# A change to a kernel

A Trainium2 kernel in Tile. Each change is traced through the code before it is run; then its result is given, and at the end why.

## The inputs

From the reference program:

~~~python
D_MODEL = 1024
BATCH = 1
SEQ = 256
DEPTH = 2
DEC_BATCH = 8
DEC_SEQ = 8
PAST_LEN = 2048
PAGE_SIZE = 128
MIX_W = D_MODEL
SSM_W = MIX_W // 2
SSM_P = 16
SSM_G = SSM_W // SSM_P
SSM_N = 64
ATTN_W = MIX_W - SSM_W
HEAD_DIM = 64
N_HEADS = ATTN_W // HEAD_DIM
N_KV = 2
GRP = N_HEADS // N_KV
KV_W = N_KV * HEAD_DIM
IN_W = SSM_W + ATTN_W + 2 * KV_W
WINDOW = 128
D_FF = 2816
PLE_DIM = 256
EPS = 1e-6
NEG_INF = -1e30
DT_MIN = 1e-3
DT_MAX = 1e-1
kernel_name = 'hymba_s5_swa_sink_macaron_step'
F32 = jnp.float32
_drawn_inputs = setup_inputs
def setup_inputs(seed: int = 0) -> dict:
    key = jax.random.key(seed)
    ks = iter(jax.random.split(key, 48))
    def nrm(shape, scale=1.0):
        return jax.random.normal(next(ks), shape, F32) * scale
    def gain(shape):
        return 1.0 + nrm(shape, 0.05)
    L = DEPTH
    inp = {}
    inp['x_prompt'] = nrm((BATCH, SEQ, D_MODEL))
    inp['x_sample'] = nrm((DEC_BATCH, DEC_SEQ, D_MODEL))
    inp['cache_k'] = nrm((L, DEC_BATCH, WINDOW, N_KV, HEAD_DIM))
    inp['cache_v'] = nrm((L, DEC_BATCH, WINDOW, N_KV, HEAD_DIM))
    inp['state_ssm_re'] = nrm((L, DEC_BATCH, SSM_G, SSM_N), 0.5)
    inp['state_ssm_im'] = nrm((L, DEC_BATCH, SSM_G, SSM_N), 0.5)
    inp['p_prompt'] = nrm((L, BATCH, SEQ, PLE_DIM))
    inp['p_sample'] = nrm((L, DEC_BATCH, DEC_SEQ, PLE_DIM))
    inp['ffn1_norm'] = gain((L, D_MODEL))
    inp['ffn1_w_gate'] = nrm((L, D_MODEL, D_FF), D_MODEL ** -0.5)
    inp['ffn1_w_up'] = nrm((L, D_MODEL, D_FF), D_MODEL ** -0.5)
    inp['ffn1_w_down'] = nrm((L, D_FF, D_MODEL), D_FF ** -0.5)
    inp['mix_norm'] = gain((L, D_MODEL))
    inp['w_in'] = nrm((L, D_MODEL, IN_W), D_MODEL ** -0.5)
    inp['ssm_lam_re'] = -0.5 + nrm((L, SSM_G, SSM_N), 0.01)
    inp['ssm_lam_im'] = jnp.pi * jnp.arange(SSM_N, dtype=F32) + nrm((L, SSM_G, SSM_N), 0.01)
    inp['ssm_log_dt'] = jax.random.uniform(next(ks), (L, SSM_G), F32, math.log(DT_MIN), math.log(DT_MAX))
    inp['ssm_b_re'] = nrm((L, SSM_G, SSM_N, SSM_P), (2 * SSM_P) ** -0.5)
    inp['ssm_b_im'] = nrm((L, SSM_G, SSM_N, SSM_P), (2 * SSM_P) ** -0.5)
    inp['ssm_c_re'] = nrm((L, SSM_G, SSM_P, SSM_N), (2 * SSM_N) ** -0.5)
    inp['ssm_c_im'] = nrm((L, SSM_G, SSM_P, SSM_N), (2 * SSM_N) ** -0.5)
    inp['ssm_d'] = nrm((L, SSM_W))
    inp['ssm_w_glu'] = nrm((L, SSM_W, SSM_W), SSM_W ** -0.5)
    inp['ssm_out_norm'] = gain((L, SSM_W))
    inp['attn_sinks'] = nrm((L, N_HEADS), 0.5)
    inp['attn_out_norm'] = gain((L, ATTN_W))
    inp['w_out'] = nrm((L, MIX_W, D_MODEL), MIX_W ** -0.5)
    inp['ffn2_norm'] = gain((L, D_MODEL))
    inp['ffn2_w_gate'] = nrm((L, D_MODEL, D_FF), D_MODEL ** -0.5)
    inp['ffn2_w_up'] = nrm((L, D_MODEL, D_FF), D_MODEL ** -0.5)
    inp['ffn2_w_down'] = nrm((L, D_FF, D_MODEL), D_FF ** -0.5)
    inp['ple_norm'] = gain((L, D_MODEL))
    inp['ple_w_gate'] = nrm((L, D_MODEL, D_MODEL), D_MODEL ** -0.5)
    inp['ple_w_proj'] = nrm((L, PLE_DIM, D_MODEL), PLE_DIM ** -0.5)
    inp['final_norm'] = gain((D_MODEL,))
    return inp
def setup_inputs(seed=0):
    import zlib
    import numpy as np
    out = dict(_drawn_inputs(seed))
    spreads = {}
    factors = {'ssm_lam_re': 17.569, 'attn_sinks': 3.283, 'ffn2_norm': 3.256, 'ple_norm': 32.742}
    for name, (base, spread) in spreads.items():
        noise = np.random.default_rng([zlib.crc32(name.encode()), seed]).standard_normal(out[name].shape)
        drawn = base * np.exp(spread * noise) if base else spread * noise
        out[name] = __import__('jax').numpy.asarray(drawn.astype(out[name].dtype))
    for name, factor in factors.items():
        out[name] = (out[name] * factor).astype(out[name].dtype)
    return out
~~~

## The kernel

This version passes the check below. Parts that the changes do not touch are left out, as marked.

~~~python
import math
from contextlib import ExitStack, nullcontext
import numpy as np
import concourse.bass as bass
import concourse.mybir as mybir
from concourse._compat import with_exitstack
from concourse.masks import make_identity
F32 = mybir.dt.float32
F32R = mybir.dt.float32r
AF = mybir.ActivationFunctionType
OP = mybir.AluOpType
AX = mybir.AxisListType
PSUM = bass.MemoryType.PSUM
DRAM = bass.MemoryType.DRAM
L = 2
P = 128
T = 320
TP = 256
D = 1024
KD = 8
FF = 22
HALVES = ((0, 12), (12, 22))
EPS = 1e-6
NC = 40
G = 32
NPRM = 44
SN = 107
STAT = (0, 107, 213)
PF = 2
WB = 4
MIXSEQ = 'w0 q0 p2 p3 u p8 e p9 v p4 i0 s0 p5 i1 r0 t0 s1 f0 x p6 i2 r1 w1 m0 f1 s2 p7 i3 r2 t1 m1 y0 f2 s3 z0 r3 y0 t2 m2 f3 z1 y0 w2 y1 m3 s4 z2 y1 f4 s5 y1 t3 w3 z3 m4 f5 y2 y2 z4 y2 y3 m5 y3 y3 a z5 z6 g0 g1 A0 n z7 A1 A2 S0 S1 S2 A3 S3'
ABUFS = {"s": 2, "p": 2, "qs": 1, "kc": 1, "vc": 1, "sx": 2, "pj": 1}
PBUFS = {"pa": 2, "pt": 3, "pc": 2, "po": 1}
KCUT = 7
NB = 32
NWARM = 14
LATER = 18
FAFTER = (5, 3, 4)
MAFTER = 2
PAFTER = 1
WTAG = ('pt', 'pt', 'pc', 'pc', 'po', 'pt', 'pc', 'pc')
@with_exitstack
def hybrid_step_kernel(ctx: ExitStack, tc, I, O):
    nc = tc.nc
    V, S, PE, PO = nc.vector, nc.scalar, nc.tensor, nc.gpsimd
    cpool = ctx.enter_context(tc.tile_pool(name="const", bufs=1))
    xpool = ctx.enter_context(tc.tile_pool(name="xres", bufs=1))
    wpool = ctx.enter_context(tc.tile_pool(name="wts", bufs=3))
    big = ctx.enter_context(tc.tile_pool(name="big", bufs=10))
    tab = ctx.enter_context(tc.tile_pool(name="tab", bufs=5))
    aux = ctx.enter_context(tc.tile_pool(name="aux", bufs=1))
    sm = ctx.enter_context(tc.tile_pool(name="small", bufs=1))
    pp_ = ctx.enter_context(tc.tile_pool(name="psum", bufs=1, space=PSUM))
    dram = ctx.enter_context(tc.tile_pool(name="scr", bufs=1, space=DRAM))
    uid = [0]
    def nm(s):
        uid[0] += 1
        return f"{s}_{uid[0]}"
    def bigt(shape, dt=F32):
        return big.tile(shape, dt, name=nm("big"), tag="big")
    def auxt(tag, shape):
        return aux.tile(shape, F32, name=nm(tag), tag=tag, bufs=ABUFS[tag])
    def pst(tag):
        return pp_.tile([P, 512], F32, name=nm(tag), tag=tag, bufs=PBUFS[tag])
    def pct():
        return pst("pc")[:, :T]
    def cp(out, in_):
        S.activation(out, in_, AF.Copy)
    xa = xpool.tile([P, 8, T], F32, name="xa")
    x = [xa[:, m, :] for m in range(8)]
    prm = cpool.tile([P, L * NPRM + 8], F32, name="prm")
    first = [wpool.tile([P, 1024], F32, name=nm("wr"), tag="wr", bufs=4) for _ in range(2)]
# ... lines 73 to 77 left out
        for raw, src in zip(first, firstw):
            headdma.append(nc.sync.dma_start(raw[:, 256 * q : 256 * q + 256],
                                             src[:, 256 * q : 256 * q + 256]).ins)
    zf = sm.tile([P, T], F32, name="zf", tag="ft", bufs=3)
    V.memset(zf, 0.0)
    zr_ = sm.tile([P, T], F32R, name="zr", tag="ft", bufs=3)
# ... lines 84 to 87 left out
    ident = cpool.tile([P, P], F32, name="ident")
    make_identity(nc, ident)
    ones = cpool.tile([P, 1], F32, name="ones")
    PO.memset(ones, 1.0)
    mhalf = cpool.tile([SN, 3], F32, name="mhalf")
    PO.memset(mhalf, -0.5)
    econ = cpool.tile([P, G], F32, name="econ")
    PO.memset(econ, math.e)
    maskp = cpool.tile([P, 384], F32, name="maskp")
    masks = cpool.tile([P, 384], F32, name="masks")
    sinkp = cpool.tile([P, L, 8], F32, name="sinkp")
    sinks = cpool.tile([P, L], F32, name="sinks")
    warm = cpool.tile([P, 1], F32, name="warm")
    S.activation(warm, ones, AF.Copy)
    GF1, GMIX, GF2, GPLE, GSSM, GATT, GDD = 0, 8, 16, 24, 32, 36, 40
    def gcol(l, off, m):
        c = l * NPRM + off + m
        return prm[:, c : c + 1]
# ... lines 106 to 135 left out
    lastdma = []
    def step(side):
        if side is not None:
            with tc.issue_after(lastwl[-1]), tc.issue_after(lastpool[-1]), tc.issue_after(lastdma[-1]):
                next(side, None)
    def wsplit(h, lo, raw, c):
        S.activation(h[:, c], raw[:, c], AF.Copy)
        lastwl.append(V.tensor_tensor(lo[:, c], raw[:, c], h[:, c].bitcast(F32),
                                      op=OP.subtract).ins)
    def wfetch():
        nxt = next(wsrc, None)
        if nxt is None:
            return
        src, n = nxt
        raw = wpool.tile([P, 1024], F32, name=nm("wr"), tag="wr", bufs=4)
        lastdma.append(nc.sync.dma_start(raw[:, :n], src).ins)
        h = wpool.tile([P, 1024], F32R, name=nm("wh"), tag="wh", bufs=WB)
        lo = wpool.tile([P, 1024], F32R, name=nm("wl"), tag="wl", bufs=WB)
        wsplit(h, lo, raw, slice(0, n))
        wready.append((h, lo))
    def wtake():
        while len(wready) < PF + 1:
            k = len(wready)
            wfetch()
            if len(wready) == k:
                break
        return wready.pop(0)
    waiting, held = [], []
    def mm3(ps, h, lo, off, pairs, start, stop):
        n = len(pairs)
        for k, (xh, xl) in enumerate(pairs):
            c = slice((off + k) * P, (off + k + 1) * P)
            with tc.issue_after(held[0]) if held else nullcontext():
                PE.matmul(ps, h[:, c], xh, start=start and k == 0, stop=False)
                PE.matmul(ps, h[:, c], xl, start=False, stop=False)
                mm = PE.matmul(ps, lo[:, c], xh, start=False, stop=stop and k == n - 1)
            if held:
                held[1] -= 3
# ... lines 174 to 180 left out
    class Norm:
        def __init__(self, nb, gain, split=True, pre=1.0):
            self.nb, self.gain, self.split, self.pre = nb, gain, split, pre
            self.acc = None
            self.sums = []
            self.h, self.l = [], []
        def add(self, m, src):
            if self.split:
                self.cut(m, src)
            self.stat(src, last=not self.split and m == self.nb - 1)
        def stat(self, src, mul=None, add=None, last=False):
            first = self.acc is None
            if first:
                self.acc = sm.tile([P, T], F32, name=nm("acc"), tag="acc", bufs=2)
            sq = self.acc if first else sm.tile([P, T], F32, name=nm("sq"), tag="sq", bufs=2)
            if mul is None:
                S.activation(sq, src, AF.Square, scale=self.pre)
            else:
                mul.tensor_tensor(sq, src, src, op=OP.mult)
            if last:
                self.sums.append(sq)
            elif not first:
                (add or V).tensor_tensor(self.acc, self.acc, sq, op=OP.add)
        def cut(self, m, src, scaled=None):
            if m % 4 == 0:
                self.h.append(bigt([P, 4, T], F32R))
                self.l.append(bigt([P, 4, T], F32R))
            h, lo = self.h[m // 4][:, m % 4, :], self.l[m // 4][:, m % 4, :]
            g = self.gain(m)
            if scaled is None:
                S.activation(h, src, AF.Copy, scale=g)
                V.scalar_tensor_tensor(lo, src, g, h.bitcast(F32), op0=OP.mult, op1=OP.subtract)
            else:
                V.scalar_tensor_tensor(src, src, g, scaled, op0=OP.mult, op1=OP.mult)
                S.activation(h, src, AF.Copy)
                V.tensor_tensor(lo, src, h.bitcast(F32), op=OP.subtract)
        def pairs(self):
            return [
                (self.h[m // 4][:, m % 4, :], self.l[m // 4][:, m % 4, :])
                for m in range(self.nb)
            ]
        def finish(self, then=None, hold=0):
            ps = pst("pa")
            for c, t0 in enumerate(STAT):
                sums = [self.acc] + self.sums
                for i, a in enumerate(sums):
                    mm = PE.matmul(ps[:SN, c : c + 1], a[:, t0 : t0 + SN], ones, start=i == 0,
                              stop=i == len(sums) - 1)
            ms = sm.tile([SN, 3], F32, name=nm("ms"), tag="ms", bufs=2)
            V.tensor_scalar(ms, ps[:SN, :3], 1.0 / (self.nb * P), EPS, op0=OP.mult, op1=OP.add)
            r4 = sm.tile([SN, 3], F32, name=nm("r4"), tag="r4", bufs=2)
            lastpool.append(PO.tensor_tensor(r4, ms, mhalf, op=OP.pow).ins)
            if then is None:
                return self.spread(r4)
            def later():
                pr = self.spread(r4)
                r = sm.tile([P, T], F32, name=nm("r"), tag="r", bufs=2)
                if self.pre == 1.0:
                    V.tensor_copy(r, pr)
                else:
                    V.tensor_scalar(r, pr, self.pre, None, op0=OP.mult)
                then(r)
            waiting.append([hold or LATER, later])
            if hold:
                held[:] = [mm.ins, hold]
        def spread(self, r4):
            pr = pst("pa")
            for c, t0 in enumerate(STAT):
                PE.transpose(pr[:, t0 : t0 + SN], r4[:, c : c + 1].to_broadcast([SN, P]),
                             ident[:SN, :SN])
            return pr[:, :T]
    def ffn(l, idx, pre, post, side=None, after=3, head=False):
# ... lines 253 to 255 left out
        def got(v):
            nonlocal r
            r = v
        if after < 5:
            S.activation(warm, pre.acc[:, 0:1], AF.Silu)
        for hi_, (m0, m1) in enumerate(HALVES):
            at = []
            def act(m, pg, pu):
                t = sm.tile([P, T], F32, name=nm("ft"), tag="ft", bufs=3)
                V.tensor_tensor(t, pg, r, op=OP.mult)
                S.activation(t, t, AF.Silu)
                a = sm.tile([P, T], F32, name=nm("fa"), tag="fa", bufs=2)
                V.tensor_tensor(a, pu, t, op=OP.mult)
                if (m - m0) % 2 == 0:
                    at.append(bigt([P, 2, 2, T], F32R))
                h, lo = at[-1][:, m % 2, 0, :], at[-1][:, m % 2, 1, :]
                S.activation(h, a, AF.Copy)
                V.tensor_tensor(lo, a, h.bitcast(F32), op=OP.subtract)
                step(side)
# ... lines 275 to 307 left out
            for mo in range(8):
# ... lines 309 to 313 left out
                t = sm.tile([P, T], F32, name=nm("fd"), tag="ft", bufs=3)
# ... lines 315 to 319 left out
    wb_d = [dram.tile([4, P, 1024], F32, name=f"wbd{l}") for l in range(L)]
    wc_d = [dram.tile([4, P, 1024], F32, name=f"wcd{l}") for l in range(L)]
    kt_d = [dram.tile([512, 240], F32, name=f"ktd{l}") for l in range(L)]
    tt_d = [dram.tile([P, 4096], F32, name=f"ttd{l}") for l in range(L)]
    gtab = []
    TWO_PI = 2.0 * math.pi
# ... lines 326 to 328 left out
    MAGIC = 12582912.0
    def st(name, shape=(P, G), bufs=1):
        return sm.tile(list(shape), F32, name=nm(name), tag=name, bufs=bufs)
    def cmul(orr, oi, ar, ai, br, bi, shape):
        t1 = st("cm1", (P, 4, G))
        t2 = st("cm2", (P, 4, G))
        n = shape[1]
        V.tensor_tensor(t1[:, :n], ar, br, op=OP.mult)
        V.tensor_tensor(t2[:, :n], ai, bi, op=OP.mult)
        V.tensor_tensor(orr, t1[:, :n], t2[:, :n], op=OP.subtract)
        t3 = st("cm3", (P, 4, G))
        t4 = st("cm4", (P, 4, G))
        V.tensor_tensor(t3[:, :n], ar, bi, op=OP.mult)
        V.tensor_tensor(t4[:, :n], ai, br, op=OP.mult)
        V.tensor_tensor(oi, t3[:, :n], t4[:, :n], op=OP.add)
    def powers(pr, pi):
        PO.memset(pr[:, 0, :], 1.0)
        PO.memset(pi[:, 0, :], 0.0)
        for m in (1, 2, 4):
            shp = [P, m, G]
            cmul(pr[:, m + 1 : 2 * m + 1, :], pi[:, m + 1 : 2 * m + 1, :],
                 pr[:, m : m + 1, :].to_broadcast(shp), pi[:, m : m + 1, :].to_broadcast(shp),
                 pr[:, 1 : m + 1, :], pi[:, 1 : m + 1, :], shp)
    def prep(l):
        yield
        lam = st("lam", (P, 3, G))
        nc.sync.dma_start(lam, I["lam"][l])
        lr, li, ld = lam[:, 0], lam[:, 1], lam[:, 2]
        bt = auxt("kc", [P, 2, G, 16])
        nc.sync.dma_start(bt, I["bt"][l])
        ct = auxt("vc", [P, 2, G, 16])
        nc.sync.dma_start(ct, I["ct"][l])
        pr, pi = st("pwr", (P, 9, G)), st("pwi", (P, 9, G))
        dt = st("dt")
        PO.tensor_tensor(dt, econ, ld, op=OP.pow)
        zr, zi = st("zr"), st("zi")
        PO.tensor_tensor(zr, lr, dt, op=OP.mult)
        PO.tensor_tensor(zi, li, dt, op=OP.mult)
        er = st("er")
        PO.tensor_tensor(er, econ, zr, op=OP.pow)
        yield
        if l == 0:
            zt = auxt("sx", [P, 4, 112])
# ... lines 372 to 385 left out
        V.tensor_scalar(zi, zi, 0.5, None, op0=OP.mult)
        h2 = st("h2")
        V.tensor_tensor(h2, zi, zi, op=OP.mult)
# ... lines 389 to 393 left out
        V.scalar_tensor_tensor(sn, sn, 1.0, zi, op0=OP.add, op1=OP.mult)
# ... lines 395 to 397 left out
        V.tensor_scalar(cs, cs, 1.0, None, op0=OP.add)
        t = st("pt")
        V.tensor_tensor(t, sn, sn, op=OP.mult)
# ... lines 401 to 404 left out
        V.scalar_tensor_tensor(us, sn, 2.0, cs, op0=OP.mult, op1=OP.mult)
# ... lines 406 to 425 left out
        V.tensor_tensor(t, uc, uc, op=OP.mult)
        V.tensor_tensor(er, us, us, op=OP.mult)
        V.tensor_tensor(t, t, er, op=OP.add)
# ... lines 429 to 450 left out
        am = st("am")
        V.tensor_scalar(am, pr[:, 1, :], -1.0, None, op0=OP.add)
        den, d2 = st("den"), st("d2")
        V.tensor_tensor(den, lr, lr, op=OP.mult)
        V.tensor_tensor(d2, li, li, op=OP.mult)
        V.tensor_tensor(den, den, d2, op=OP.add)
        V.reciprocal(den, den)
        qr, qi, q2 = st("qr"), st("qi"), st("q2")
        V.tensor_tensor(qr, am, lr, op=OP.mult)
        V.tensor_tensor(q2, pi[:, 1, :], li, op=OP.mult)
        V.tensor_tensor(qr, qr, q2, op=OP.add)
        V.tensor_tensor(qr, qr, den, op=OP.mult)
        V.tensor_tensor(qi, pi[:, 1, :], lr, op=OP.mult)
        V.tensor_tensor(q2, am, li, op=OP.mult)
        V.tensor_tensor(qi, qi, q2, op=OP.subtract)
        V.tensor_tensor(qi, qi, den, op=OP.mult)
        shb = [P, G, 16]
        bb = auxt("sx", [P, 2, G, 16])
        tb = auxt("s", [P, G, 16])
        qrb, qib = qr.unsqueeze(2).to_broadcast(shb), qi.unsqueeze(2).to_broadcast(shb)
        V.tensor_tensor(bb[:, 0], bt[:, 0], qrb, op=OP.mult)
        V.tensor_tensor(tb, bt[:, 1], qib, op=OP.mult)
        V.tensor_tensor(bb[:, 0], bb[:, 0], tb, op=OP.subtract)
        V.tensor_tensor(bb[:, 1], bt[:, 1], qrb, op=OP.mult)
        V.tensor_tensor(tb, bt[:, 0], qib, op=OP.mult)
        V.tensor_tensor(bb[:, 1], bb[:, 1], tb, op=OP.add)
        qb = auxt("sx", [P, 1088])
        bst = qb[:, 0:512].rearrange("p (g c) -> p g c", c=16)
        V.tensor_copy(bst[0:64], bb[0:64, 0])
        V.tensor_copy(bst[64:128], bb[64:128, 1])
        yield
        q = qb[:, 512:1088].rearrange("p (t k g) -> p t k g", t=2, k=9)
        prr, pir = st("prr", (P, 8, G)), st("pir", (P, 8, G))
        for k in range(8):
            cp(prr[:, 7 - k], pr[:, k])
            cp(pir[:, 7 - k], pi[:, k])
        V.tensor_copy(q[0:64, 0, 0:8], prr[0:64])
        V.tensor_copy(q[64:128, 0, 0:8], pir[64:128])
        V.tensor_scalar(q[0:64, 1, 0:8], pir[0:64], -1.0, None, op0=OP.mult)
        V.tensor_copy(q[64:128, 1, 0:8], prr[64:128])
        yield
        for gb in range(4):
            es = []
            for hf in range(2):
                gs = slice(gb * 8 + hf * 4, gb * 8 + hf * 4 + 4)
                e = auxt("s", [P, 4, 8, 16])
                e2 = auxt("p", [P, 4, 8, 16])
                sh = [P, 4, 8, 16]
                for i, o in ((0, e), (1, e2)):
                    V.tensor_tensor(
                        o,
                        q[:, i, 0:8, gs].rearrange("p k g -> p g k").unsqueeze(3).to_broadcast(sh),
                        bb[:, i, gs, :].unsqueeze(2).to_broadcast(sh), op=OP.mult)
                V.tensor_tensor(e, e, e2, op=OP.add)
                es.append(e)
            yield
            for hf in range(2):
                wst = auxt("p", [P, 4, P])
                pw = pst("pa")
                for g in range(4):
                    PE.transpose(pw[:, g * P : (g + 1) * P],
                                 es[hf][:, g].rearrange("p k q -> p (k q)"), ident)
                cp(wst, pw.rearrange("p (g c) -> p g c", g=4))
                nc.sync.dma_start(wb_d[l][gb][:, hf * 512 : hf * 512 + 512],
                                  wst.rearrange("p g c -> p (g c)"))
            yield
        qc = q
        V.tensor_copy(qc[0:64, 0], pr[0:64])
        V.tensor_scalar(qc[64:128, 0], pi[64:128], -1.0, None, op0=OP.mult)
        V.tensor_scalar(qc[0:64, 1], pi[0:64], -1.0, None, op0=OP.mult)
        V.tensor_scalar(qc[64:128, 1], pr[64:128], -1.0, None, op0=OP.mult)
        ktd = kt_d[l][:, 112:].rearrange("(p b q j) c -> j b p q c", b=2, q=4, j=4)
        pk = None
        for gb in range(4):
            cas = []
            for hf in range(2):
                gs = slice(gb * 8 + hf * 4, gb * 8 + hf * 4 + 4)
                ca = auxt("s", [P, 4, 9, 16])
                c2 = auxt("p", [P, 4, 9, 16])
                sh = [P, 4, 9, 16]
                for i, o in ((0, ca), (1, c2)):
                    V.tensor_tensor(
# ... lines 533 to 551 left out
            if gb % 2 == 1:
                if gb == 1:
                    kt2 = auxt("kc", [P, 2, 512])
                kt = kt2[:, gb // 2]
                cp(kt, pk)
                for j in range(4):
                    p0 = j * 32 + (j % 2) * 16
                    nc.sync.dma_start(ktd[j, gb // 2],
                                      kt[p0 : p0 + 16].rearrange("p (q c) -> p q c", c=P))
            yield
        src = kt_d[l].rearrange("(p g) c -> p g c", g=G)
        for i in range(8):
            dst = tt_d[l][i * 16 : i * 16 + 16, :].rearrange("p (g c) -> p g c", c=P)
            PO.dma_start(dst, src[:, :, (7 - i) * 16 : (7 - i) * 16 + P])
            if i % 4 == 3:
                yield
    def mix(l, pre, post):
        xs = pre.pairs()
        rr = []
        pend = []
        groups = [0]
        tabs = {}
        ud = dram.tile([4 * P, 8, NC], F32, name=f"ud{l}")
        def load(kind, gb):
            t = tabs[kind, gb] = tab.tile([P, 8, P], F32, name=nm(kind), tag="tab")
            src = {"wb": wb_d[l][gb], "wc": wc_d[l][gb], "tt": tt_d[l][:, gb * 1024 : (gb + 1) * 1024]}
            nc.sync.dma_start(t.rearrange("p g c -> p (g c)"), src[kind])
        for gb in range(4):
            load("wb", gb)
        u2 = bigt([P, 4, 8, NC])
        U = bigt([P, G, NC])
        Vt = bigt([P, G, NC])
        qT = bigt([P, 4, T])
        kv = []
        def proj(m):
            h, lo = wtake()
            ps = pct() if m in (0, 1, 4, 5, 6, 7) else pst("pt")[:, :T]
            mm3(ps, h, lo, 0, xs, True, True)
            pend.append((m, ps))
            groups[0] += 1
            if groups[0] == MAFTER:
                pre.finish(rr.append)
            drain()
        def proj2(m):
            w = [wtake(), wtake()]
            ps = [pct(), pct()]
            for k0, k1 in ((0, KCUT), (KCUT, 8)):
                for p, (wh, wl) in zip(ps, w):
                    mm3(p, wh, wl, k0, xs[k0:k1], k0 == 0, k1 == 8)
            pend.extend(((m, ps[0]), (m + 1, ps[1])))
            groups[0] += 2
            if groups[0] == MAFTER:
                pre.finish(rr.append)
            drain()
        def drain(need=None):
            if need is not None and not rr and any(m == need for m, _ in pend):
                waiting.pop(0)[1]()
            while rr and pend:
                evac(*pend.pop(0))
        def evac(m, ps):
            r = rr[0]
            if m < 4:
                V.tensor_tensor(u2[:, m].rearrange("p j c -> p c j"),
                                ps.rearrange("p (c j) -> p c j", j=8),
                                r.rearrange("p (c j) -> p c j", j=8), op=OP.mult)
            elif m < 8:
                V.tensor_tensor(qT[:, m - 4, :], ps, r, op=OP.mult)
            else:
                t = sm.tile([P, T], F32, name=nm("kv"), tag=f"kv{m}", bufs=1)
                V.tensor_tensor(t, ps, r, op=OP.mult)
                PO.dma_start(O["kvT"][l, m - 8], t)
                kv.append(t)
        behind = []
        def shuffle(k):
            for gb in range(4):
                drain(gb)
                nc.sync.dma_start(ud[gb * P : gb * P + P], u2[:, gb])
            src = ud.rearrange("(g p) j c -> j p g c", p=16)
            for j in range(8):
                nc.sync.dma_start(U[j * 16 : j * 16 + 16], src[j])
        def chunk_in(gb):
            pv = pst("pa")
            for g in range(8):
                for e in range(0, P, 64):
                    mm = PE.matmul(pv[e : e + 64, g * NC : (g + 1) * NC],
                                   tabs["wb", gb][:, g, e : e + 64], U[:, gb * 8 + g, :],
                                   start=True, stop=True)
            behind[:] = [mm.ins]
            cp(Vt[:, gb * 8 : gb * 8 + 8, :], pv[:, : 8 * NC].rearrange("p (g c) -> p g c", g=8))
        gr, gi, ect, est, dec = gtab[l]
        H = bigt([P, G, NC])
        fin = st("fin", (P, G, 9))
        h0 = st("h0", (P, G, 8))
        nc.sync.dma_start(h0, I["h0"][l])
        PO.memset(H[:, :, 0:1], 0.0)
        S.activation(H[:, :, NB:NC], h0, AF.Copy)
        def rotate(gb):
            gs = slice(gb * 8, gb * 8 + 8)
            v = Vt[:, gs, 0:NB]
            c, z = ect[:, gs], est[:, gs]
            tg = auxt("s", [P, 3, 8, NB])
            t, w, g = tg[:, 0], tg[:, 1], tg[:, 2]
            def turn(src):
                V.tensor_tensor(t, src, c, op=OP.mult)
                V.tensor_tensor(w[0:64], src[64:128], z[64:128], op=OP.mult)
                V.tensor_tensor(w[64:128], src[0:64], z[0:64], op=OP.mult)
            turn(v)
            V.tensor_tensor(t, t, w, op=OP.subtract)
            V.tensor_tensor_scan(g.rearrange("p g c -> p (g c)"),
                                 dec[:, gs].rearrange("p g c -> p (g c)"),
                                 t.rearrange("p g c -> p (g c)"), 0.0, OP.mult, OP.add)
            turn(g)
            V.tensor_tensor(H[:, gs, 1:NB], t[:, :, 0 : NB - 1], w[:, :, 0 : NB - 1], op=OP.add)
            V.tensor_tensor(fin[:, gs, 8:9], t[:, :, NB - 1 : NB], w[:, :, NB - 1 : NB], op=OP.add)
        kct = auxt("kc", [P, 8, P])
        nc.sync.dma_start(kct, I["kc"][l])
        vct = auxt("vc", [P, 8, P])
        nc.sync.dma_start(vct, I["vc"][l])
        ya = bigt([P, 4, T])
        vtok = sm.tile([P, 3, P], F32, name=nm("vtok"), tag="vtok", bufs=1)
        qs = auxt("qs", [P, 8, 2, 32])
        hold = {}
        def attn_setup():
            kT, vT = kv
            hold["kT"] = kT
            pv = pst("pt")
            for c, t0 in enumerate((0, P, T - P)):
                PE.transpose(pv[:, c * P : (c + 1) * P], vT[:, t0 : t0 + P], ident)
            cp(vtok, pv[:, : 3 * P].rearrange("p (c d) -> p c d", c=3))
            PO.memset(qs, 0.0)
        def sample_q():
            for kvh in range(2):
                pz = slice(kvh * 64, kvh * 64 + 64)
                cp(qs[pz, :, kvh, :].rearrange("p b (m i) -> p m b i", m=4),
                   qT[pz, :, TP:T].rearrange("p m (b i) -> p m b i", i=8))
        class Prompt:
            def __init__(self, m):
                self.m = m
            def scores(self):
                m, kT = self.m, hold["kT"]
                s = self.s = auxt("s", [P, 2, 386])
                PO.tensor_copy(s[:, :, 0:386:385],
                               sinkp[:, l, 2 * m : 2 * m + 2].unsqueeze(2).to_broadcast([P, 2, 2]))
                for k in range(2):
                    pz = slice(k * 64, k * 64 + 64)
                    ps = pst("pt")
                    PE.matmul(ps[:, 0:256], qT[pz, m, P : 2 * P], kT[pz, 0:256],
                              start=True, stop=True)
                    PE.matmul(ps[:, 256:384], qT[pz, m, 0:P], kT[pz, 0:P], start=True, stop=True)
                    V.scalar_tensor_tensor(s[:, k, 1:385], ps[:, 0:384], 0.125, maskp,
                                           op0=OP.mult, op1=OP.add)
                mneg = sm.tile([P, 2, 2], F32, name=nm("mneg"), tag="mneg", bufs=2)
                dn = sm.tile([P, 2, 2, 2], F32, name=nm("dn"), tag="dn", bufs=2)
# ... lines 705 to 713 left out
            def flip(self):
                pt = self.pt = auxt("p", [P, 6, P])
                for n in (1, 0):
                    pp = pst("pt")
                    for kb in range(n + 1):
                        for k in range(2):
                            c = kb * 2 + k
                            r0 = (1 if n else 257) + kb * P
                            PE.transpose(pp[:, c * P : (c + 1) * P], self.s[:, k, r0 : r0 + P], ident)
                    w = 2 * (n + 1)
                    cp(pt[:, 2 * n : 2 * n + w], pp[:, : w * P].rearrange("p (c q) -> p c q", c=w))
            def mix(self):
                po = pst("po")
                for n in (1, 0):
                    for kb in range(n + 1):
                        for k in range(2):
                            PE.matmul(po[k * 64 : k * 64 + 64, n * P : (n + 1) * P],
                                      vtok[:, kb, k * 64 : k * 64 + 64],
                                      self.pt[:, 2 * n + kb * 2 + k, :], start=kb == 0, stop=kb == n)
                cp(ya[:, self.m, 0:TP], po[:, 0:TP])
        class Sample:
            def __init__(self, tp):
                self.tp = tp
            def scores(self):
                tp = self.tp
                if tp == 0:
                    sample_q()
                ps = pst("pt")[:, :384].rearrange("p (t c) -> p t c", t=2)
                for t in range(2):
                    for bl in range(2):
                        b = 4 * tp + 2 * t + bl
                        PE.matmul(ps[bl * 64 : bl * 64 + 64, t, 0:P],
                                  qs[:, b].rearrange("p k c -> p (k c)"), kct[:, b, :],
                                  start=True, stop=True)
                for t in range(2):
                    b = 4 * tp + 2 * t
                    PE.matmul(ps[:, t, P:192], qs[:, b : b + 2].rearrange("p b k c -> p (b k c)"),
                              hold["kT"][:, TP:T], start=True, stop=True)
                s = self.s = sm.tile([P, 2, 193], F32, name=nm("ss"), tag="ss", bufs=2)
# ... lines 753 to 761 left out
                mneg = sm.tile([P, 2], F32, name=nm("sneg"), tag="sneg", bufs=2)
                V.tensor_reduce(mneg, s, axis=AX.X, op=OP.max, negate=True)
                dn = sm.tile([P, 2, 2], F32, name=nm("sdn"), tag="sdn", bufs=2)
# ... lines 765 to 770 left out
            def flip(self):
                pp = pst("pt")
                for t in range(2):
                    PE.transpose(pp[:, t * P : (t + 1) * P], self.s[:, t, 0:P], ident)
                for t in range(2):
                    PE.transpose(pp[:, (2 + t) * P : (3 + t) * P], self.s[:, t, 64:192], ident)
                pt = self.pt = auxt("p", [P, 4, P])
                cp(pt, pp.rearrange("p (t c) -> p t c", t=4))
            def mix(self):
                tp = self.tp
                if tp == 0:
                    hold["pos"] = pst("po")
                pos = hold["pos"][:, :256].rearrange("p (b c) -> p b c", b=8)
                pt = self.pt.rearrange("p (h b) (l k c) -> p h k (b l) c", h=2, l=2, k=2)
                for k in range(2):
                    PE.matmul(pos[k * 64 : k * 64 + 64, 4 * tp : 4 * tp + 4, :],
                              vtok[64:, 2, k * 64 : k * 64 + 64], pt[64:, 1, k],
                              start=True, stop=False)
                for b in range(4):
                    for k in range(2):
                        PE.matmul(pos[k * 64 : k * 64 + 64, 4 * tp + b, :],
                                  vct[:, 4 * tp + b, k * 64 : k * 64 + 64], pt[:, 0, k, b],
                                  start=False, stop=b == 3)
                if tp == 1:
                    cp(ya[:, :, TP:T].rearrange("p m (b i) -> p b m i", i=8),
                       pos.rearrange("p b (m i) -> p b m i", m=4))
        yg = bigt([P, 4, T])
        ygh, ygl = bigt([P, 4, T], F32R), bigt([P, 4, T], F32R)
        def chunk_out(gb):
            tt_, wc_ = tabs["tt", gb], tabs["wc", gb]
            yx = auxt("sx", [NC, 8, 8, 16])
            py = pst("pa")
            for g2 in range(4):
                for src, w, first in ((U, tt_, True), (H, wc_, False)):
                    for e in range(2):
                        g8 = g2 * 2 + e
                        PE.matmul(py[e * 64 : e * 64 + NC, g2 * P : (g2 + 1) * P],
                                  src[:, gb * 8 + g8, :], w[:, g8, :],
                                  start=first, stop=not first)
                if g2 == 1:
                    yield
            for e in range(2):
                cp(yx[:, :, e::2, :].rearrange("c j g p -> c g j p"),
                   py[e * 64 : e * 64 + NC].rearrange("c (g j p) -> c g j p", g=4, j=8))
            yield
            po = pst("pa")
            for j in range(8):
                PE.transpose(po[:, j * NC : (j + 1) * NC],
                             yx[:, j].rearrange("c g p -> c (g p)"), ident[:NC, :NC])
            V.scalar_tensor_tensor(yg[:, gb, :].rearrange("p (c j) -> p j c", j=8),
                                   u2[:, gb], gcol(l, GDD, gb),
                                   po[:, :T].rearrange("p (j c) -> p j c", j=8),
                                   op0=OP.mult, op1=OP.add)
            t = sm.tile([P, T], F32, name=nm("ge"), tag="ft", bufs=3)
            S.activation(t, yg[:, gb, :], AF.Square, scale=math.sqrt(0.044715))
            V.scalar_tensor_tensor(t, t, 1.0, yg[:, gb, :], op0=OP.add, op1=OP.mult)
            S.activation(t, t, AF.Tanh, scale=math.sqrt(2.0 / math.pi))
            V.scalar_tensor_tensor(yg[:, gb, :], t, 1.0, yg[:, gb, :], op0=OP.add, op1=OP.mult)
            S.activation(ygh[:, gb, :], yg[:, gb, :], AF.Copy)
            V.tensor_tensor(ygl[:, gb, :], yg[:, gb, :], ygh[:, gb, :].bitcast(F32),
                            op=OP.subtract)
            yield
        ns = Norm(4, lambda m: gcol(l, GSSM, m), pre=0.25)
        na = Norm(4, lambda m: gcol(l, GATT, m))
        ygp = [(ygh[:, k, :], ygl[:, k, :]) for k in range(4)]
        def glu(mp):
            h, lo = wtake()
            for mm in range(2):
                m = mp * 2 + mm
                ps = pct()
                mm3(ps, h, lo, mm * 4, ygp, True, True)
                t = sm.tile([P, T], F32, name=nm("gs"), tag="ft", bufs=3)
                S.activation(t, ps, AF.Tanh, scale=0.25)
                V.scalar_tensor_tensor(yg[:, m, :], t, 1.0, yg[:, m, :], op0=OP.add, op1=OP.mult)
                ns.stat(yg[:, m, :])
        acc = {}
        def wout(n, mp):
            h, lo = wtake()
            for mm in range(2):
                mo = mp * 2 + mm
                nrm = ns if n == "wos" else na
                first = mo not in acc
                if first:
                    acc[mo] = pst(WTAG[mo])[:, :T]
                mm3(acc[mo], h, lo, mm * 4, nrm.pairs(), first, not first)
                if not first:
                    V.tensor_tensor(x[mo], x[mo], acc[mo], op=OP.add)
                    post(mo)
        def attn_norm():
            for m in range(4):
                na.stat(ya[:, m, :])
            na.finish(lambda ra: [na.cut(m, ya[:, m, :], ra) for m in range(4)], 12)
        def ssm_norm():
            ns.finish(lambda rs: [ns.cut(m, yg[:, m, :], rs) for m in range(4)], 12)
        un = [Prompt(m) for m in range(4)] + [Sample(0), Sample(1)]
        co = [chunk_out(gb) for gb in range(4)]
        ops = {
            "p": proj, "q": proj2, "i": chunk_in, "u": shuffle, "r": rotate,
            "v": lambda k: attn_setup(), "s": lambda k: un[k].scores(),
            "f": lambda k: un[k].flip(), "m": lambda k: un[k].mix(),
            "y": lambda k: next(co[k], None), "g": glu,
            "a": lambda k: attn_norm(), "n": lambda k: ssm_norm(),
            "x": lambda k: ple_load(l), "z": ple_proj,
            "t": lambda k: load("tt", k), "w": lambda k: load("wc", k),
            "e": lambda k: S.activation(warm, rr[0][:, 0:1], AF.Exp),
            "A": lambda k: wout("woa", k), "S": lambda k: wout("wos", k),
        }
        for o in seq:
            with tc.issue_after(behind[0]) if behind and o[0] in "pzg" else nullcontext():
                ops[o[0]](int(o[1:] or 0))
        shp = [P, G, 8]
        ft = auxt("s", [P, 2, G, 8])
        V.tensor_tensor(ft[:, 0], h0, gr.unsqueeze(2).to_broadcast(shp), op=OP.mult)
        for a, b in ((0, 64), (64, 0)):
            V.tensor_tensor(ft[a : a + 64, 1], h0[b : b + 64],
                            gi[b : b + 64].unsqueeze(2).to_broadcast([64, G, 8]), op=OP.mult)
        V.tensor_tensor(ft[:, 0], ft[:, 0], Vt[:, :, NB:NC], op=OP.add)
        V.tensor_tensor(fin[:, :, 0:8], ft[:, 0], ft[:, 1], op=OP.add)
        PO.dma_start(O["hf"][l], fin)
        PO.dma_start(O["kcs"][l], kct[:, :, 8:P])
        PO.dma_start(O["vcs"][l], vct[8:P])
    pj_now = {}
    def ple_load(l):
        pj = pj_now["pj"] = auxt("pj", [P, 8, T])
        praw = pj[:, 6:8]
        nc.sync.dma_start(praw, I["pT"][l])
        pp = bigt([P, 2, 2, T], F32R)
        for k in range(2):
            S.activation(pp[:, k, 0, :], praw[:, k, :], AF.Copy)
            V.tensor_tensor(pp[:, k, 1, :], praw[:, k, :], pp[:, k, 0, :].bitcast(F32),
                            op=OP.subtract)
        pj_now["pairs"] = [(pp[:, k, 0, :], pp[:, k, 1, :]) for k in range(2)]
    def ple_proj(m):
        if m % 4 == 0:
            pj_now["w"] = wtake()
        ps = pct()
        mm3(ps, *pj_now["w"], (m % 4) * 2, pj_now["pairs"], True, True)
        cp(pj_now["pj"][:, m, :], ps)
    def ple(l, pre, post):
        xs = pre.pairs()
        r = None
        def got(v):
            nonlocal r
            r = v
# ... lines 915 to 917 left out
        def gate(m, pg):
            t = sm.tile([P, T], F32, name=nm("pg"), tag="ft", bufs=3)
            V.tensor_tensor(t, pg, r, op=OP.mult)
            S.activation(t, t, AF.Sigmoid)
            V.tensor_tensor(t, pj[:, m, :], t, op=OP.mult)
            V.tensor_tensor(x[m], x[m], t, op=OP.add)
            post(m)
# ... lines 925 to 934 left out
    for raw in first:
        next(wsrc)
        wready.append((wpool.tile([P, 1024], F32R, name=nm("wh"), tag="wh", bufs=WB),
                       wpool.tile([P, 1024], F32R, name=nm("wl"), tag="wl", bufs=WB)))
# ... lines 939 to 967 left out
        S.activation(x[m], x[m], AF.Copy, scale=gf)
    r = pre.finish()
    for i, (m0, m1) in enumerate(((0, 1), (1, 3), (3, 6), (6, 8))):
# ... lines 971 to 973 left out
def _blocks(w, mper, kper=None):
    n, k, m = w.shape
    a = w.reshape(n, k // P, P, m // (P * mper), mper, P)
    a = a.transpose(0, 3, 2, 4, 1, 5)
    return a.reshape(n, m // (P * mper), P, mper * (k // P) * P)
def _cols(v):
    n, f = v.shape
    return v.reshape(n, f // P, P).transpose(2, 0, 1)
def _layout(inp):
    np_ = {k: np.asarray(v) for k, v in inp.items()}
    A = {}
# ... lines 985 to 1038 left out
_OUTS = {
# ... lines 1040 to 1045 left out
def _build(arrays):
    import concourse.bacc as _bacc
    import concourse.tile as _tile
    nc = _bacc.Bacc("TRN2", target_bir_lowering=False, num_devices=1,
                     dynamic_dma_scratch_size=4096)
    I = {
        n: nc.dram_tensor(n, a.shape, mybir.dt.from_np(a.dtype), kind="ExternalInput").ap()
        for n, a in arrays.items()
    }
    O = {n: nc.dram_tensor("o_" + n, s, F32, kind="ExternalOutput").ap() for n, s in _OUTS.items()}
    with _tile.TileContext(nc) as tc:
        hybrid_step_kernel(tc, I, O)
    return nc
# ... lines 1059 to 1069 left out
    hf = R["hf"].reshape(L, 2, 64, G, 9)
# ... lines 1071 to 1074 left out
def kernel(**inputs):
    from concourse.bass_utils import run_bass_kernel_spmd as _run
    arrays = _layout(inputs)
    nc = _build(arrays)
    r = _run(nc, [arrays], core_ids=[0])
    return _unlayout({n: np.asarray(r.results[0]["o_" + n]) for n in _OUTS})
~~~

## The check

Each version is built for the chip and then run in the instruction-level simulator with its race detector on. The run must end, and the outputs must be finite and agree with the reference within bounds. A version can fail by a data race, a semaphore race, a deadlock, NaN or inf, wrong values, a read of memory that it has not written, or a refusal by the build. The simulator fills memory that was never written with NaN and refuses most reads of bytes that still belong to an earlier tile. Tile gives a tile its slot at its first write; tiles of one tag take their slots in the order in which the code first writes them, while other ready work may be reordered; a deadlock over slots is found when the kernel is built. The race detector takes semaphore waits and drains, with what follows from them, as order. Queue order serves between TensorE's matmuls and transposes, except in the row-tile case below; on another engine it does not order a compute instruction's write after an earlier compute instruction's read, whatever the distance. It also counts as data races, when nothing orders them, two engines on one PSUM bank and 32-partition quadrant, reads included; two matmuls from different row tiles of one tiling mode into one bank and quadrant; and two Pool instructions in which different Q7 cores both read or both write the same 16 partitions, the cores being counted from each operand's start partition. A wait on an engine's compute instruction covers its earlier compute instructions. Most reads of SBUF or PSUM bytes last written under another tensor's name are refused, padding included.

## Change 1, to the kernel above

~~~diff
--- before.py
+++ after.py
@@ -28,7 +28,7 @@
 STAT = (0, 107, 213)
 PF = 2
 WB = 4
-MIXSEQ = 'w0 q0 p2 p3 u p8 e p9 v p4 i0 s0 p5 i1 r0 t0 s1 f0 x p6 i2 r1 w1 m0 f1 s2 p7 i3 r2 t1 m1 y0 f2 s3 z0 r3 y0 t2 m2 f3 z1 y0 w2 y1 m3 s4 z2 y1 f4 s5 y1 t3 w3 z3 m4 f5 y2 y2 z4 y2 y3 m5 y3 y3 a z5 z6 g0 g1 A0 n z7 A1 A2 S0 S1 S2 A3 S3'
+MIXSEQ = 'w0 q0 p2 p3 u p8 e p9 v p4 s0 p5 f0 p6 i0 t0 r0 i1 w1 r1 i2 t1 r2 s1 i3 w2 r3 x p7 m0 f1 y0 s2 y0 m1 y0 s3 t2 f2 y1 w3 m2 f3 y1 s4 m3 y1 z0 y2 t3 z1 f4 y2 z2 s5 z3 y2 f5 y3 m4 z4 y3 y3 z5 z6 m5 a g0 g1 A0 n z7 A1 A2 S0 S1 S2 A3 S3'
 ABUFS = {"s": 2, "p": 2, "qs": 1, "kc": 1, "vc": 1, "sx": 2, "pj": 1}
 PBUFS = {"pa": 2, "pt": 3, "pc": 2, "po": 1}
 KCUT = 7
@@ -153,6 +153,9 @@
         lo = wpool.tile([P, 1024], F32R, name=nm("wl"), tag="wl", bufs=WB)
         wsplit(h, lo, raw, slice(0, n))
         wready.append((h, lo))
+    def later_load(out, src):
+        with tc.issue_after(lastdma[-1]):
+            nc.sync.dma_start(out, src)
     def wtake():
         while len(wready) < PF + 1:
             k = len(wready)
@@ -351,6 +354,8 @@
                  pr[:, 1 : m + 1, :], pi[:, 1 : m + 1, :], shp)
     def prep(l):
         yield
+        if l == 0:
+            yield
         lam = st("lam", (P, 3, G))
         nc.sync.dma_start(lam, I["lam"][l])
         lr, li, ld = lam[:, 0], lam[:, 1], lam[:, 2]
@@ -465,6 +470,7 @@
         V.tensor_tensor(qi, qi, q2, op=OP.subtract)
         V.tensor_tensor(qi, qi, den, op=OP.mult)
         shb = [P, G, 16]
+        yield
         bb = auxt("sx", [P, 2, G, 16])
         tb = auxt("s", [P, G, 16])
         qrb, qib = qr.unsqueeze(2).to_broadcast(shb), qi.unsqueeze(2).to_broadcast(shb)
@@ -480,40 +486,6 @@
         V.tensor_copy(bst[64:128], bb[64:128, 1])
         yield
         q = qb[:, 512:1088].rearrange("p (t k g) -> p t k g", t=2, k=9)
-        prr, pir = st("prr", (P, 8, G)), st("pir", (P, 8, G))
-        for k in range(8):
-            cp(prr[:, 7 - k], pr[:, k])
-            cp(pir[:, 7 - k], pi[:, k])
-        V.tensor_copy(q[0:64, 0, 0:8], prr[0:64])
-        V.tensor_copy(q[64:128, 0, 0:8], pir[64:128])
-        V.tensor_scalar(q[0:64, 1, 0:8], pir[0:64], -1.0, None, op0=OP.mult)
-        V.tensor_copy(q[64:128, 1, 0:8], prr[64:128])
-        yield
-        for gb in range(4):
-            es = []
-            for hf in range(2):
-                gs = slice(gb * 8 + hf * 4, gb * 8 + hf * 4 + 4)
-                e = auxt("s", [P, 4, 8, 16])
-                e2 = auxt("p", [P, 4, 8, 16])
-                sh = [P, 4, 8, 16]
-                for i, o in ((0, e), (1, e2)):
-                    V.tensor_tensor(
-                        o,
-                        q[:, i, 0:8, gs].rearrange("p k g -> p g k").unsqueeze(3).to_broadcast(sh),
-                        bb[:, i, gs, :].unsqueeze(2).to_broadcast(sh), op=OP.mult)
-                V.tensor_tensor(e, e, e2, op=OP.add)
-                es.append(e)
-            yield
-            for hf in range(2):
-                wst = auxt("p", [P, 4, P])
-                pw = pst("pa")
-                for g in range(4):
-                    PE.transpose(pw[:, g * P : (g + 1) * P],
-                                 es[hf][:, g].rearrange("p k q -> p (k q)"), ident)
-                cp(wst, pw.rearrange("p (g c) -> p g c", g=4))
-                nc.sync.dma_start(wb_d[l][gb][:, hf * 512 : hf * 512 + 512],
-                                  wst.rearrange("p g c -> p (g c)"))
-            yield
         qc = q
         V.tensor_copy(qc[0:64, 0], pr[0:64])
         V.tensor_scalar(qc[64:128, 0], pi[64:128], -1.0, None, op0=OP.mult)
@@ -565,6 +537,40 @@
             PO.dma_start(dst, src[:, :, (7 - i) * 16 : (7 - i) * 16 + P])
             if i % 4 == 3:
                 yield
+        prr, pir = st("prr", (P, 8, G)), st("pir", (P, 8, G))
+        for k in range(8):
+            cp(prr[:, 7 - k], pr[:, k])
+            cp(pir[:, 7 - k], pi[:, k])
+        V.tensor_copy(q[0:64, 0, 0:8], prr[0:64])
+        V.tensor_copy(q[64:128, 0, 0:8], pir[64:128])
+        V.tensor_scalar(q[0:64, 1, 0:8], pir[0:64], -1.0, None, op0=OP.mult)
+        V.tensor_copy(q[64:128, 1, 0:8], prr[64:128])
+        yield
+        for gb in range(4):
+            es = []
+            for hf in range(2):
+                gs = slice(gb * 8 + hf * 4, gb * 8 + hf * 4 + 4)
+                e = auxt("s", [P, 4, 8, 16])
+                e2 = auxt("p", [P, 4, 8, 16])
+                sh = [P, 4, 8, 16]
+                for i, o in ((0, e), (1, e2)):
+                    V.tensor_tensor(
+                        o,
+                        q[:, i, 0:8, gs].rearrange("p k g -> p g k").unsqueeze(3).to_broadcast(sh),
+                        bb[:, i, gs, :].unsqueeze(2).to_broadcast(sh), op=OP.mult)
+                V.tensor_tensor(e, e, e2, op=OP.add)
+                es.append(e)
+            yield
+            for hf in range(2):
+                wst = auxt("p", [P, 4, P])
+                pw = pst("pa")
+                for g in range(4):
+                    PE.transpose(pw[:, g * P : (g + 1) * P],
+                                 es[hf][:, g].rearrange("p k q -> p (k q)"), ident)
+                cp(wst, pw.rearrange("p (g c) -> p g c", g=4))
+                nc.sync.dma_start(wb_d[l][gb][:, hf * 512 : hf * 512 + 512],
+                                  wst.rearrange("p g c -> p (g c)"))
+            yield
     def mix(l, pre, post):
         xs = pre.pairs()
         rr = []
@@ -625,10 +631,10 @@
         def shuffle(k):
             for gb in range(4):
                 drain(gb)
-                nc.sync.dma_start(ud[gb * P : gb * P + P], u2[:, gb])
+                PO.dma_start(ud[gb * P : gb * P + P], u2[:, gb])
             src = ud.rearrange("(g p) j c -> j p g c", p=16)
             for j in range(8):
-                nc.sync.dma_start(U[j * 16 : j * 16 + 16], src[j])
+                PO.dma_start(U[j * 16 : j * 16 + 16], src[j])
         def chunk_in(gb):
             pv = pst("pa")
             for g in range(8):
@@ -642,7 +648,7 @@
         H = bigt([P, G, NC])
         fin = st("fin", (P, G, 9))
         h0 = st("h0", (P, G, 8))
-        nc.sync.dma_start(h0, I["h0"][l])
+        later_load(h0, I["h0"][l])
         PO.memset(H[:, :, 0:1], 0.0)
         S.activation(H[:, :, NB:NC], h0, AF.Copy)
         def rotate(gb):
@@ -670,6 +676,7 @@
         ya = bigt([P, 4, T])
         vtok = sm.tile([P, 3, P], F32, name=nm("vtok"), tag="vtok", bufs=1)
         qs = auxt("qs", [P, 8, 2, 32])
+        na = Norm(4, lambda m: gcol(l, GATT, m))
         hold = {}
         def attn_setup():
             kT, vT = kv
@@ -684,6 +691,22 @@
                 pz = slice(kvh * 64, kvh * 64 + 64)
                 cp(qs[pz, :, kvh, :].rearrange("p b (m i) -> p m b i", m=4),
                    qT[pz, :, TP:T].rearrange("p m (b i) -> p m b i", i=8))
+        def attn_stat(m):
+            if na.acc is None:
+                na.acc = sm.tile([P, T], F32, name=nm("acc"), tag="acc", bufs=2)
+                hold["acc"] = True
+            else:
+                hold["acc"] = False
+            if m is not None:
+                sq = na.acc if hold["acc"] else sm.tile([P, T], F32, name=nm("sq"), tag="sq", bufs=2)
+                S.activation(sq[:, 0:TP], ya[:, m, 0:TP], AF.Square)
+                if not hold["acc"]:
+                    V.tensor_tensor(na.acc[:, 0:TP], na.acc[:, 0:TP], sq[:, 0:TP], op=OP.add)
+                return
+            sq = sm.tile([P, 4, 64], F32, name=nm("sq"), tag="sq", bufs=2)
+            S.activation(sq, ya[:, :, TP:T], AF.Square)
+            V.tensor_tensor(sq[:, 0:2], sq[:, 0:2], sq[:, 2:4], op=OP.add)
+            V.tensor_tensor(na.acc[:, TP:T], sq[:, 0], sq[:, 1], op=OP.add)
         class Prompt:
             def __init__(self, m):
                 self.m = m
@@ -731,6 +754,7 @@
                                       vtok[:, kb, k * 64 : k * 64 + 64],
                                       self.pt[:, 2 * n + kb * 2 + k, :], start=kb == 0, stop=kb == n)
                 cp(ya[:, self.m, 0:TP], po[:, 0:TP])
+                attn_stat(self.m)
         class Sample:
             def __init__(self, tp):
                 self.tp = tp
@@ -794,6 +818,7 @@
                 if tp == 1:
                     cp(ya[:, :, TP:T].rearrange("p m (b i) -> p b m i", i=8),
                        pos.rearrange("p b (m i) -> p b m i", m=4))
+                    attn_stat(None)
         yg = bigt([P, 4, T])
         ygh, ygl = bigt([P, 4, T], F32R), bigt([P, 4, T], F32R)
         def chunk_out(gb):
@@ -831,7 +856,6 @@
                             op=OP.subtract)
             yield
         ns = Norm(4, lambda m: gcol(l, GSSM, m), pre=0.25)
-        na = Norm(4, lambda m: gcol(l, GATT, m))
         ygp = [(ygh[:, k, :], ygl[:, k, :]) for k in range(4)]
         def glu(mp):
             h, lo = wtake()
@@ -857,11 +881,9 @@
                     V.tensor_tensor(x[mo], x[mo], acc[mo], op=OP.add)
                     post(mo)
         def attn_norm():
-            for m in range(4):
-                na.stat(ya[:, m, :])
-            na.finish(lambda ra: [na.cut(m, ya[:, m, :], ra) for m in range(4)], 12)
+            na.finish(lambda ra: [na.cut(m, ya[:, m, :], ra) for m in range(4)])
         def ssm_norm():
-            ns.finish(lambda rs: [ns.cut(m, yg[:, m, :], rs) for m in range(4)], 12)
+            ns.finish(lambda rs: [ns.cut(m, yg[:, m, :], rs) for m in range(4)])
         un = [Prompt(m) for m in range(4)] + [Sample(0), Sample(1)]
         co = [chunk_out(gb) for gb in range(4)]
         ops = {
@@ -893,7 +915,7 @@
     def ple_load(l):
         pj = pj_now["pj"] = auxt("pj", [P, 8, T])
         praw = pj[:, 6:8]
-        nc.sync.dma_start(praw, I["pT"][l])
+        later_load(praw, I["pT"][l])
         pp = bigt([P, 2, 2, T], F32R)
         for k in range(2):
             S.activation(pp[:, k, 0, :], praw[:, k, :], AF.Copy)
~~~

### Trace

1. The hunks, in order.
 - `MIXSEQ`: same ops, new order after `p4`. It touches, among others, tags `tab`, `big`, `s`, `p`, `ss` and PSUM `pa`, `pt`, `pc`, `po`.
 - `later_load`: a sync DMA queued behind `lastdma[-1]`.
 - `prep`: one more yield at l == 0 and one before `bb`. The `wb` block moves behind the `kt`/`tt_d` part (tags `sx`, `s`, `p`, `pa`).
 - `shuffle`: 4 + 8 DMAs go from sync to Pool.
 - `h0` and `praw` use `later_load`.
 - `na` is created earlier. `attn_stat` fills `na.acc` piecewise (`acc`, `sq`).
 - `attn_norm` and `ssm_norm` lose the hold of 12.

2. `tab`, 5 slots. The setup loads wb0..3 and `w0` makes five. `t0` needs wb0 back, and `i0` stands before it. `w1` follows `i1`, `t1` follows `i2`, and `w2` follows `i3`. The slots then hold w0, t0, w1, t1, w2. `t2` comes after three `y0`, and the matmuls of `chunk_out(0)` end in the second, so w0 and t0 are free for `t2` and `w3`. `t3` follows three `y1`, which free t1 and w1. The first `y2` needs t2 and w2, both loaded by then. The first `y3` stands after `t3`. Each generator gets exactly three calls, the number of its yields. No load waits on an op behind it.

3. `big`, 10 slots of 5120 bytes. First writes run: xs (4), H by `PO.memset(H[:, :, 0:1], 0.0)` (5), u2 (6), U (7), qT at `p4` (8), Vt at `i0` (9), pp at `x` (10). Next is ya at `m0`. Does it find a slot? `p7` now precedes `m0` and is the last reader of xs, so four slots return: ya, yg, ygh, ygl. That is ten again. `na.cut` needs two. By then qT (last read in `s4`) and U, H, u2 (last read in `y3`) are free. `ns.cut` takes the other two. The next norm's tiles at `post(0)` come after z7 (pp), g1 (ygh, ygl) and the cuts (ya, yg). This ring closes, with less pressure than before, since `m0` formerly stood ahead of `p7`.

4. `behind` puts p7 after the last matmul of `i3`. Could i3 need p7? It needs U, wb3, a `pa` bank and Vt, and Vt is slot 9. Nothing there comes from p7, so there is no cycle.

5. Small tags. `s` (2): s0 is freed by f0; r0, r1, r2 pass through; s1 and r3 overlap; f1 frees s1; s2 and s3 fill both, and f2, f3 free them. `p` (2): f1 follows m0, f2 follows m1, f3 follows m2, f4 follows m3, and f5 takes the second slot beside f4. `po` (1): m0 to m3 each end in a copy, and `hold["pos"]` lives from m4 to m5 with no other `po` between; A2 comes later. `pa` (2): one `py` at a time, then `po`; the y calls of different blocks do not interleave.

6. Data readiness. s0 reads qT[:,0] (p4) and kT (p8); s1 needs p5, s2 p6, s3 p7, all earlier. `sample_q` in s4 needs p4..p7 and the `qs` memset in `v`, also earlier. Each r follows its i and each y its r. Weight takes stay q0, p2, p3, p8, p9, p4..p7, z0, z4, g0, g1, A0, so the order does not change even if `weight_order` keeps its own list.

7. `attn_stat`. First trip m = 0: `na.acc` is None, so the tile is made and Square writes columns 0:256. m = 1..3: `sq[:, 0:TP]` is written and the add reads just those columns. Sample trip at m5: `hold["acc"]` is False, `sq` is [P, 4, 64], 256 floats in a slot of 320, wholly written. Then 0:2 += 2:4, and `na.acc[:, TP:T]` gets sq[0] + sq[1]. Is any column of acc read unwritten? STAT windows are 0..107, 107..214, 213..320; 0:256 plus 256:320 covers them, and `a` follows `m5`. The sum over four blocks is what `na.stat` formed, with pre = 1.0. `sums` is `[acc]`, so start and stop fall on one matmul.

8. `acc` slots: the mixer norm's acc is last read in `pre.finish`, na.acc lives until `a`, ns.acc starts in g0. Two suffice.

9. Hold removed: `waiting.append([hold or LATER, later])` now counts 18. Are the pairs ready for `na.pairs()` in A0? The countdown in `mm3` is left out. `held[1] -= 3` counts matmuls. In that unit g0 alone gives 2·4·3 = 24 after `a`; after `n`, z7 gives 6 and A1 24. Both pass 18 before A0 and S0. A unit of pairs would give 16 at A0, but no printed line says so.

10. Pool shuffle. `PO.dma_start(ud[...], u2[:, gb])` needs evac, which needs r, which needs the earlier Pool `pow`; no later Pool op feeds it. The U loads read DRAM that the four writes fill. The Trainium skill warns that one queue does not order dependent DMAs, so completion waits are needed; Tile generates them for the `ud` tile, as for any tile, whichever engine issues. Each U load is 16 × 32 runs of 160 bytes, 512 runs, as many as the existing `tt_d` Pool DMAs. No cast or transpose is involved.

11. `later_load`: the edge points to an already traced sync instruction. That raw load waits on earlier splits and matmuls, none needing h0 or praw. Readers of h0 and praw keep their data dependence.

12. The `prep` move. q is overwritten first with pr/pi for `kt`, then with prr/pir for `wb`; Tile tracks this reuse on one tile. The `wb` block writes q[.., 0:8] and reads just that. `pr`, `pi`, `bb` keep their names. bb now lives across the `kt` part: `sx` has two slots, bb and qb, and the printed `kt` lines take `s`, `p`, `kc`. Lines 533 to 551 are left out, so a third `sx` tile there cannot be excluded but is not shown.

13. Is `wb_d` written before `load("wb", gb)` at mix start? The printed yields for l = 0 make 20 calls before the last wb write, against 22 printed `step(side)` calls per ffn. Hidden yields may add to that; the draining of `side` is in left-out lines of ffn or the driver. Nothing printed shows an unfinished generator.

14. Forecast. No printed line leads to a fault. The riskiest new access is the read of `wb_d` at mix start now that its writes come last in `prep`; the 22 printed steps of the ffn close it as far as printed. Next is `na.pairs()` in A0 under the longer countdown, closed by g0's 24 matmuls. The expected result is a pass, with some doubt over the hidden step counts.

Verdict before the run: it passes the check (chance of passing: 74 in 100).

### Result

The version passed the check.

## Why change 1 passed

A near version deadlocked:

~~~text
DeadlockException: Deadlock detected!
Tile sx_649_3778 (needed by I-3811, InstActivation from kernel.py::68) is waiting for a slot of tag 'sx' of pool 'aux' (bufs=2); all of that tag's slots are held by sx_612_3601, sx_630_3687.
Tile wh_697_4071 (needed by I-4073, InstActivation from kernel.py::142) is waiting for a slot of tag 'wh' of pool 'wts' (bufs=4); all of that tag's slots are held by wh_604_3550, wh_645_3764, wh_672_3928, wh_684_4008.
Tile wr_728_4245 (needed by I-4246, InstDMACopy from kernel.py::151) is waiting for a slot of tag 'wr' of pool 'wts' (bufs=4); all of that tag's slots are held by wr_696_4069, wr_705_4113, wr_714_4161, wr_723_4213.
[cut]
~~~

From that version to this one:

~~~diff
--- before.py
+++ after.py
@@ -29,5 +29,5 @@
 PF = 2
 WB = 4
-MIXSEQ = 'w0 q0 p2 p3 u p8 e p9 v p4 s0 p5 f0 p6 i0 t0 r0 i1 w1 r1 i2 t1 r2 s1 i3 w2 r3 x p7 m0 f1 y0 s2 y0 m1 s3 f2 t2 y1 w3 m2 f3 y1 m3 s4 z0 t3 y2 z1 f4 y2 z2 s5 z3 y3 f5 y2 y1 y0 m4 z4 y3 y3 z5 z6 m5 a g0 g1 A0 n z7 A1 A2 S0 S1 S2 A3 S3'
+MIXSEQ = 'w0 q0 p2 p3 u p8 e p9 v p4 s0 p5 f0 p6 i0 t0 r0 i1 w1 r1 i2 t1 r2 s1 i3 w2 r3 x p7 m0 f1 y0 s2 y0 m1 y0 s3 t2 f2 y1 w3 m2 f3 y1 s4 m3 y1 z0 y2 t3 z1 f4 y2 z2 s5 z3 y2 f5 y3 m4 z4 y3 y3 z5 z6 m5 a g0 g1 A0 n z7 A1 A2 S0 S1 S2 A3 S3'
 ABUFS = {"s": 2, "p": 2, "qs": 1, "kc": 1, "vc": 1, "sx": 2, "pj": 1}
 PBUFS = {"pa": 2, "pt": 3, "pc": 2, "po": 1}
~~~

`chunk_out` could most easily have broken. It writes `yx`, from `auxt("sx", ...)`, in its second call and reads it last in the third, in `PE.transpose(po[:, j * NC ...`. `ABUFS` gives `"sx": 2`. The passing `MIXSEQ` makes each block's three y calls before the next block's first, so a single `yx` is live at a time.

The near string gives block 0 and block 1 two calls each, leaves both third calls until `f5 y2 y1 y0`, and makes block 2's second call before them. The message fits. Line 68 of kernel.py is the body of `cp`, and the only printed `cp` into an `sx` tile is the one into `yx`. `sx_649_3778` waits while `sx_612_3601` and `sx_630_3687` hold the tag. Counting the printed `nm` calls along the near string gives 18 from block 0's `yx` to block 1's and 19 from there to block 2's, just as the three names do, so the holders are blocks 0 and 1 and the waiter is block 2.

Reordering cannot rescue it. Block 2's `py` holds one of the two `pa` slots until that copy, and block 3's `py`, written next, can hold the other. The next `pa` tile is block 2's `po`, which itself needs the missing `yx`; the `po` tiles that would free blocks 1 and 0 come after it in tag order. The `wh` and `wr` waits likely follow from this.

The deciding rule, given with the check, is that tiles of one tag take slots in the order of their first writes. The build finds the cycle, so no program reaches a chip.

The trace in hindsight. Step 5 decided it: "the y calls of different blocks do not interleave" is the property that the near version breaks. The step applied it only to `pa`; the mixer's `sx` tiles were never counted, and step 12 counts `sx` only in `prep`, so the real risk was closed in part. Steps 9, 12 and 13 rested on left-out lines. For the inputs run, the result settles that `na.pairs()` was ready at `A0` under the count of 18, that `sx` sufficed in `prep`, and that `wb_d` was written before its loads. It leaves the countdown's unit and the hidden yields unseen.

To carry over. When a sequence string reorders the stages of several generators, count for each pool tag the tiles alive between first write and last read, and check, when the slots are full, that no last read standing behind a later tile's first write depends, by data or by tag order, on that write or on work behind it.
